# Two-layer RWKV-7 trunk with convolution branch and two half-step FFNs

A Trainium2 kernel in Tile, and a series of changes to it. Each change is traced through the code, then its result is given.

The kernel keeps the activations as a high and a low F32R part in SBUF and runs, per layer, a feed-forward block, a mixer and a second feed-forward block. `mixer` opens one SBUF pool `mp` and one PSUM pool. For each of four head groups it calls `prep_pair` twice, `scores` with `inverse`, and `scan`, which carries a state tile `sv` over eight 64-token chunks and ends in `post`. The convolution and gate work is a list of 32 closures that `filler` drains between and inside these calls. Tile derives the semaphores from tile accesses, and each tag's slots pass from one tile to the next when the earlier tile's accesses are done.

## The inputs

The reference program's inputs, by name, type and shape:

~~~text
x: float32 [1, 512, 1024]
meta_tokens: float32 [16, 1024]
ln1_g: float32 [2, 1024]
ln1_b: float32 [2, 1024]
ffn1_wg: float32 [2, 1024, 2816]
ffn1_wu: float32 [2, 1024, 2816]
ffn1_wd: float32 [2, 2816, 1024]
w_in: float32 [2, 1024, 7424]
time_mix: float32 [2, 3328]
conv_w: float32 [2, 31, 1024]
conv_b: float32 [2, 1024]
conv_ln_g: float32 [2, 1024]
conv_ln_b: float32 [2, 1024]
conv_wo: float32 [2, 1024, 1024]
w0: float32 [2, 1024]
w_up: float32 [2, 64, 1024]
a0: float32 [2, 1024]
a_up: float32 [2, 64, 1024]
g_up: float32 [2, 128, 1024]
k_k: float32 [2, 1024]
k_a: float32 [2, 1024]
r_k: float32 [2, 16, 64]
lnx_g: float32 [2, 1024]
lnx_b: float32 [2, 1024]
rwkv_wo: float32 [2, 1024, 1024]
w_out: float32 [2, 1024, 1024]
ln2_g: float32 [2, 1024]
ln2_b: float32 [2, 1024]
ffn2_wg: float32 [2, 1024, 2816]
ffn2_wu: float32 [2, 1024, 2816]
ffn2_wd: float32 [2, 2816, 1024]
ln3_g: float32 [2, 1024]
ln3_b: float32 [2, 1024]
~~~

## The kernel

This version passes the check below.

~~~python
from contextlib import ExitStack
import concourse.bass as bass
import concourse.tile as tile
from concourse import mybir
from concourse.masks import make_identity
F32 = mybir.dt.float32
F32R = mybir.dt.float32r
AF = mybir.ActivationFunctionType
ALU = mybir.AluOpType
AX = mybir.AxisListType
PSUM = bass.MemoryType.PSUM
DRAM = bass.MemoryType.DRAM
P = 128
D = 1024
KT = D // P
SEQ = 512
NM = 16
T = NM + SEQ
DEPTH = 2
F = 2816
FT = F // P
FH = FT // 2
TAPS = 31
HS = 64
C = 64
NCH = SEQ // C
LN_EPS = 1e-5
GN_EPS = 64e-5
ALPHA = (2 * DEPTH) ** 0.25
DECAY = 0.6065306597126334
WB = (2, 2)
CONV_POOL = (1, 3, 5)
VECS = ["ln1_g", "ln1_b", "conv_b", "conv_ln_g", "conv_ln_b", "w0", "a0", "k_k", "k_a",
        "r_k", "lnx_g", "lnx_b", "ln2_g", "ln2_b", "ln3_g", "ln3_b"]
class Trunk:
    def __init__(self, ctx, tc, ins, out):
        self.ctx, self.tc, self.nc, self.d, self.out = ctx, tc, tc.nc, ins, out
    def nosync(self, later, earlier):
        self.tc.add_manual_dep(
            later.ins, earlier.ins.name,
            mybir.DependencyInfo(mybir.DependencyClass.NoSync, mybir.DependencyReason.DATA),
            reason="psum accumulation group order")
    def split(self, x, hi, lo):
        self.nc.scalar.copy(hi, x)
        self.nc.vector.tensor_tensor(lo, x, hi.bitcast(F32), op=ALU.subtract)
    def wunit(self, *srcs):
        srcs = [s if isinstance(s, tuple) else (slice(0, P), s) for s in srcs]
        kt = srcs[0][1].shape[1]
        raw = self.wp.tile([P, KT, P], F32, name="w_raw", bufs=WB[0])
        hi = self.wp.tile([P, KT, P], F32R, name="w_hi", bufs=WB[1])
        lo = self.wp.tile([P, KT, P], F32R, name="w_lo", bufs=WB[1])
        for r, src in srcs:
            self.nc.sync.dma_start(out=raw[r, :kt], in_=src)
        self.split(raw[:, :kt], hi[:, :kt], lo[:, :kt])
        return hi, lo
    def halves(self, x, t0, n):
        return x[:, t0:t0 + 2 * n].rearrange("p (h n) -> p h n", h=2)
    def mac(self, pm, w, x, t0, n, nk, wk=0, xk=0, first=True, last=True):
        hi, lo = w
        xh, xl = x
        nc = self.nc
        for k in range(nk):
            for j, (a, b) in enumerate(((hi, xh), (hi, xl), (lo, xh))):
                for h in range(2):
                    s = t0 + h * n
                    nc.tensor.matmul(
                        pm[:, h, :n], a[:, wk + k, :], b[:, xk + k, s:s + n],
                        start=first and k == 0 and j == 0,
                        stop=last and k == nk - 1 and j == 2)
    def setup(self):
        nc, tc, ctx = self.nc, self.tc, self.ctx
        cp = self.cp = ctx.enter_context(tc.tile_pool(name="const", bufs=1))
        self.lp = ctx.enter_context(tc.tile_pool(name="layer", bufs=2))
        self.wp = ctx.enter_context(tc.tile_pool(name="weights", bufs=3))
        self.dp = ctx.enter_context(tc.tile_pool(name="scratch", bufs=1, space=DRAM))
        self.ident = cp.tile([P, P], F32, name="ident")
        make_identity(nc, self.ident)
        self.ones = cp.tile([P, P], F32, name="ones")
        nc.vector.memset(self.ones, 1.0 / D)
        self.bones = cp.tile([P, P], F32, name="bones")
        nc.vector.memset(self.bones, 0.0)
        for h in range(2):
            nc.vector.memset(self.bones[h * HS:(h + 1) * HS, h * HS:(h + 1) * HS], 1.0)
        self.msk = cp.tile([P, 2, C], F32, name="msk")
        nc.vector.memset(self.msk, 1.0)
        self.msk0 = cp.tile([NM, 2, NM], F32, name="msk0")
        nc.vector.memset(self.msk0, 1.0)
        for i, op in enumerate((ALU.is_gt, ALU.is_ge)):
            for h in range(2):
                m = self.msk[h * C:(h + 1) * C, i, :]
                nc.gpsimd.affine_select(out=m, in_=m, compare_op=op, fill=0.0, base=0,
                                        pattern=[[1, C]], channel_multiplier=-1)
            m = self.msk0[:, i, :]
            nc.gpsimd.affine_select(out=m, in_=m, compare_op=op, fill=0.0, base=0,
                                    pattern=[[1, NM]], channel_multiplier=-1)
        self.smask = cp.tile([P, T], F32, name="smask")
        nc.vector.memset(self.smask, 1.0)
        nc.vector.memset(self.smask[:, 0:1], 0.0)
        nc.vector.memset(self.smask[:, NM::C], 0.0)
        self.eps = cp.tile([P, 2], F32, name="eps")
        nc.vector.memset(self.eps[:, 0:1], LN_EPS)
        nc.vector.memset(self.eps[:, 1:2], GN_EPS)
        self.e1 = [cp.tile([P, T + 1], F32, name=f"e1_{i}") for i in range(2)]
        for e in self.e1:
            nc.vector.memset(e[:, 0:1], 0.0)
        self.e1i = 0
        self.xh = cp.tile([P, KT, T], F32R, name="xh")
        self.xl = cp.tile([P, KT, T], F32R, name="xl")
        self.x = (self.xh, self.xl)
    def load_x(self):
        nc, tc = self.nc, self.tc
        with tc.tile_pool(name="xin", bufs=1) as xp, \
                tc.tile_pool(name="xin_ps", bufs=3, space=PSUM) as pp:
            meta = xp.tile([NM, D], F32, name="meta")
            nc.sync.dma_start(out=meta, in_=self.d["meta_tokens"])
            xt = []
            for i in range(SEQ // P):
                t = xp.tile([P, D], F32, name=f"xt{i}")
                nc.sync.dma_start(out=t, in_=self.d["x"][0, i * P:(i + 1) * P, :])
                xt.append(t)
            for o in range(KT):
                ps = pp.tile([P, 2, 512], F32, name="ps")
                cs = slice(o * P, (o + 1) * P)
                nc.tensor.transpose(ps[:, 0, 0:NM], meta[:, cs], self.ident[:NM, :NM])
                for i in range(4):
                    t0 = NM + (i % 2) * P if i < 2 else (i % 2) * P
                    nc.tensor.transpose(ps[:, i // 2, t0:t0 + P], xt[i][:, cs], self.ident)
                for h, (a, n) in enumerate(((0, NM + 2 * P), (NM + 2 * P, 2 * P))):
                    hi = self.xh[:, o, a:a + n]
                    nc.scalar.copy(hi, ps[:, h, :n])
                    nc.vector.tensor_tensor(self.xl[:, o, a:a + n], ps[:, h, :n],
                                            hi.bitcast(F32), op=ALU.subtract)
    def layer_vectors(self, l):
        nc, tc, lp = self.nc, self.tc, self.lp
        with tc.tile_pool(name=f"vec{l}", bufs=1) as vp, \
                tc.tile_pool(name=f"vec_ps{l}", bufs=2, space=PSUM) as pp:
            nat = vp.tile([P, P], F32, name="nat")
            for i, nme in enumerate(VECS):
                src = self.d[nme][l]
                if nme == "r_k":
                    src = src.rearrange("h n -> (h n)")
                nc.sync.dma_start(out=nat[i * KT:(i + 1) * KT, :],
                                  in_=src.rearrange("(o p) -> o p", p=P))
            tmn = vp.tile([26, P], F32, name="tmn")
            nc.sync.dma_start(out=tmn, in_=self.d["time_mix"][l].rearrange("(o p) -> o p", p=P))
            cwn = vp.tile([TAPS, D], F32, name="cwn")
            nc.sync.dma_start(out=cwn, in_=self.d["conv_w"][l])
            self.vec = lp.tile([P, P], F32, name="vec")
            ps = pp.tile([P, 512], F32, name="ps")
            nc.tensor.transpose(ps[:, 0:P], nat, self.ident)
            nc.tensor.transpose(ps[:, P:P + 26], tmn, self.ident[:26, :26])
            nc.scalar.copy(self.vec, ps[:, :P])
            self.tm = lp.tile([P, 26], F32, name="tm")
            nc.scalar.copy(self.tm, ps[:, P:P + 26])
            self.omtm = lp.tile([P, 26], F32, name="omtm")
            nc.vector.tensor_scalar(self.omtm, self.tm, -1.0, 1.0, op0=ALU.mult, op1=ALU.add)
            ps = pp.tile([P, 512], F32, name="ps")
            for o in range(KT):
                nc.tensor.transpose(ps[:, o * TAPS:(o + 1) * TAPS], cwn[:, o * P:(o + 1) * P],
                                    self.ident[:TAPS, :TAPS])
            self.cw = lp.tile([P, KT, TAPS], F32, name="cw")
            nc.scalar.copy(self.cw.rearrange("p o t -> p (o t)"), ps[:, :KT * TAPS])
            self.nkk = lp.tile([P, KT], F32, name="nkk")
            nc.vector.tensor_scalar_mul(self.nkk, self.v8("k_k"), -1.0)
            self.omka = lp.tile([P, KT], F32, name="omka")
            nc.vector.tensor_scalar(self.omka, self.v8("k_a"), -1.0, 1.0,
                                    op0=ALU.mult, op1=ALU.add)
    def v8(self, name):
        i = VECS.index(name)
        return self.vec[:, i * KT:(i + 1) * KT]
    def v1(self, name, o):
        i = VECS.index(name) * KT + o
        return self.vec[:, i:i + 1]
    def layer_norm(self, y, ssum, t0, n, gname, bname, pool, psp, dst, silu=False, keep=None):
        nc = self.nc
        for h in range(2):
            s = slice(t0 + h * n, t0 + (h + 1) * n)
            yh = y[:, :, s]
            mean = psp.tile([P, 512], F32, name="st")
            nc.tensor.matmul(mean[:, :n], self.ones, ssum[:, s], start=True, stop=True)
            sq = pool.tile([P, KT, 264], F32, name="ln_sq", bufs=1)
            for g in range(2):
                ks = slice(4 * g, 4 * g + 4)
                mb = mean[:, None, :n].to_broadcast([P, 4, n])
                nc.vector.tensor_tensor(yh[:, ks], yh[:, ks], mb, op=ALU.subtract)
                nc.scalar.activation(sq[:, ks, :n], yh[:, ks], AF.Square)
            nc.vector.tensor_tensor(sq[:, 0:4, :n], sq[:, 0:4, :n], sq[:, 4:8, :n], op=ALU.add)
            nc.vector.tensor_tensor(sq[:, 0:2, :n], sq[:, 0:2, :n], sq[:, 2:4, :n], op=ALU.add)
            nc.vector.tensor_tensor(sq[:, 0, :n], sq[:, 0, :n], sq[:, 1, :n], op=ALU.add)
            var = psp.tile([P, 512], F32, name="st")
            nc.tensor.matmul(var[:, :n], self.ones, sq[:, 0, :n], start=True, stop=True)
            rstd = pool.tile([P, 264], F32, name="ln_rstd", bufs=2)
            nc.scalar.activation(rstd[:, :n], var[:, :n], AF.Sqrt, bias=self.eps[:, 0:1])
            nc.vector.reciprocal(rstd[:, :n], rstd[:, :n])
            for g in range(2):
                ks = slice(4 * g, 4 * g + 4)
                rb = rstd[:, None, :n].to_broadcast([P, 4, n])
                nc.vector.tensor_tensor(yh[:, ks], yh[:, ks], rb, op=ALU.mult)
                for o in range(4 * g, 4 * g + 4):
                    nc.scalar.activation(yh[:, o], yh[:, o], AF.Silu if silu else AF.Identity,
                                         bias=self.v1(bname, o), scale=self.v1(gname, o))
                if dst is not None:
                    self.split(yh[:, ks], dst[0][:, ks, s], dst[1][:, ks, s])
    def add_sum(self, ssum, y, o, t0, n):
        s = slice(t0, t0 + 2 * n)
        if o == 1:
            self.nc.vector.tensor_tensor(ssum[:, s], y[:, 0, s], y[:, 1, s], op=ALU.add)
        elif o > 1:
            self.nc.vector.tensor_tensor(ssum[:, s], ssum[:, s], y[:, o, s], op=ALU.add)
    def residual(self, y, o, t0, n):
        s = slice(t0, t0 + 2 * n)
        for part in self.x:
            self.nc.vector.scalar_tensor_tensor(
                y[:, o, s], part[:, o, s].bitcast(F32), ALPHA, y[:, o, s],
                op0=ALU.mult, op1=ALU.add)
    def ffn(self, l, which, t0, n, gname, bname, final=False):
        nc, tc = self.nc, self.tc
        wg = self.d[f"ffn{which}_wg"][l].rearrange("(k p) c -> p k c", p=P)
        wu = self.d[f"ffn{which}_wu"][l].rearrange("(k p) c -> p k c", p=P)
        wd = self.d[f"ffn{which}_wd"][l].rearrange("(k p) c -> p k c", p=P)
        with tc.tile_pool(name=f"ffn{l}{which}", bufs=2) as fp, \
                tc.tile_pool(name=f"ffn_ps{l}{which}", bufs=1, space=PSUM) as pp:
            y = fp.tile([P, KT, T], F32, name="y", bufs=1)
            ssum = fp.tile([P, T], F32, name="ssum", bufs=1)
            for fh in range(2):
                hh = fp.tile([P, FH, T], F32R, name="hh", bufs=1)
                hl = fp.tile([P, FH, T], F32R, name="hl", bufs=1)
                for f in range(FH):
                    fc = fh * FH + f
                    cs = slice(fc * P, (fc + 1) * P)
                    w = self.wunit(wg[:, :, cs])
                    pg = pp.tile([P, 2, 512], F32, name="mm", bufs=3)
                    self.mac(pg, w, self.x, t0, n, KT)
                    w = self.wunit(wu[:, :, cs])
                    pu = pp.tile([P, 2, 512], F32, name="mm", bufs=3)
                    self.mac(pu, w, self.x, t0, n, KT)
                    g = fp.tile([P, T], F32, name="g")
                    gv = self.halves(g, t0, n)
                    nc.scalar.activation(gv, pg[:, :, :n], AF.Silu)
                    nc.vector.tensor_tensor(gv, gv, pu[:, :, :n], op=ALU.mult)
                    s = slice(t0, t0 + 2 * n)
                    self.split(g[:, s], hh[:, f, s], hl[:, f, s])
                for o in range(KT):
                    cs = slice(o * P, (o + 1) * P)
                    pd = pp.tile([P, 2, 512], F32, name="mm", bufs=3)
                    for a, b in ((0, 6), (6, FH)):
                        w = self.wunit(wd[:, fh * FH + a:fh * FH + b, cs])
                        self.mac(pd, w, (hh, hl), t0, n, b - a, xk=a, first=a == 0, last=b == FH)
                    yv = self.halves(y[:, o, :], t0, n)
                    if fh == 0:
                        nc.scalar.mul(yv, pd[:, :, :n], 0.5)
                        self.residual(y, o, t0, n)
                    else:
                        nc.vector.scalar_tensor_tensor(yv, pd[:, :, :n], 0.5, yv,
                                                       op0=ALU.mult, op1=ALU.add)
                        self.add_sum(ssum, y, o, t0, n)
            with tc.tile_pool(name=f"ln{l}{which}", bufs=2) as np_:
                class St:
                    def tile(s_, shape, dt, name):
                        return pp.tile(shape, dt, name=name, bufs=2)
                self.layer_norm(y, ssum, t0, n, gname, bname, np_, St(),
                                None if final else self.x)
                if final:
                    self.store(y, t0, n, np_, pp)
    def store(self, y, t0, n, pool, pp):
        nc = self.nc
        for i in range(SEQ // P):
            ps = pp.tile([P, 2, 512], F32, name="mm", bufs=3)
            a = t0 + i * P
            for o in range(KT):
                nc.tensor.transpose(ps[:, o // 4, (o % 4) * P:(o % 4 + 1) * P],
                                    y[:, o, a:a + P], self.ident)
            ot = pool.tile([P, D], F32, name="ot", bufs=2)
            nc.vector.tensor_copy(ot[:, 0:512], ps[:, 0, :])
            nc.scalar.copy(ot[:, 512:1024], ps[:, 1, :])
            nc.sync.dma_start(out=self.out[0, i * P:(i + 1) * P, :], in_=ot)
    def mixer(self, l, last):
        nc, tc = self.nc, self.tc
        self.l, self.last = l, last
        self.t0, self.n = (NM, SEQ // 2) if last else (0, T // 2)
        self.w_in = self.d["w_in"][l].rearrange("(k p) c -> p k c", p=P)
        dram = lambda name, shape: self.dp.tile(shape, F32, name=f"{name}{l}")
        self.ys = dram("yscr", [D, T])
        self.cs = dram("cscr", [D, T])
        self.bs = dram("bscr", [D, T])
        self.gs = dram("gscr", [2 * D, T])
        self.ms = dram("mscr", [4, NCH * 4, C, C])
        self.ms0 = dram("mscr0", [4, 4, NM, NM])
        self.xs = dram("xscr", [4, 3, NCH * 4, 32, 32])
        self.xs0 = dram("xscr0", [4, 4, 32, 32])
        with tc.tile_pool(name=f"mix{l}", bufs=1) as mp, \
                tc.tile_pool(name=f"mix_ps{l}", bufs=1, space=PSUM) as pp:
            self.mp, self.pp = mp, pp
            self.mixer_begin()
            fill = []
            for ct in range(KT):
                fill += [lambda ct=ct: self.glu_b(ct), lambda ct=ct: self.glu_a(ct)]
            fill += [lambda o=o: self.gate(o) for o in range(2 * KT)]
            def filler(n):
                for _ in range(min(n, len(fill))):
                    fill.pop(0)()
            Q = self.prep()
            self.prep_pair(0, 0, Q)
            filler(2)
            self.prep_pair(0, 1, Q)
            self.scores(0, Q)
            for q in range(4):
                N = None
                if q < 3:
                    filler(1)
                    N = self.prep()
                    self.prep_pair(q + 1, 0, N)
                    filler(1)
                else:
                    filler(4)
                self.scan(q, Q, filler)
                if q < 3:
                    self.prep_pair(q + 1, 1, N)
                    self.scores(q + 1, N)
                Q = N
            filler(len(fill))
        self.mixer_end()
    def mm(self):
        return self.pp.tile([P, 2, 512], F32, name="mm", bufs=2)
    def proj(self, col):
        w = self.wunit(self.w_in[:, :, col * P:(col + 1) * P])
        pm = self.mm()
        self.mac(pm, w, self.x, 0, T // 2, KT)
        return pm
    def tv(self, x):
        return self.halves(x, 0, T // 2)
    def pv(self, pm):
        return pm[:, :, :T // 2]
    def token_mix(self, pm, i, out):
        nc = self.nc
        e = self.e1[self.e1i]
        self.e1i ^= 1
        nc.scalar.activation(self.halves(e, 1, T // 2), self.pv(pm), AF.Copy,
                             scale=self.tm[:, i:i + 1])
        nc.vector.scalar_tensor_tensor(self.tv(out), self.pv(pm), self.omtm[:, i:i + 1],
                                       self.tv(e[:, 0:T]), op0=ALU.mult, op1=ALU.add)
    def tmp(self, name="tmp", bufs=4, dt=F32):
        return self.mp.tile([P, T], dt, name=name, bufs=bufs)
    def mixer_begin(self):
        nc, mp = self.nc, self.mp
        z = self.tmp()
        self.token_mix(self.proj(40), 24, z)
        nc.scalar.activation(z[0:64, :], z[0:64, :], AF.Tanh)
        self.wa = (mp.tile([P, T], F32R, name="wah"), mp.tile([P, T], F32R, name="wal"))
        self.split(z, *self.wa)
        z = self.tmp()
        self.token_mix(self.proj(41), 25, z)
        nc.scalar.activation(z, z, AF.Sigmoid)
        self.sg = (mp.tile([P, T], F32R, name="sgh"), mp.tile([P, T], F32R, name="sgl"))
        self.split(z, *self.sg)
        self.sb = mp.tile([P, NCH, 4, 2 * C], F32, name="sb")
        nc.vector.memset(self.sb[32:64, :, :, 0:32], 0.0)
        self.u = []
        for i in range(2):
            u = mp.tile([P, TAPS - 1 + T], F32, name=f"cu{i}")
            nc.vector.memset(u[:, 0:TAPS - 1], 0.0)
            self.u.append(u)
    def glu_b(self, ct):
        pb = self.proj(8 + ct)
        self.glu_s = self.tmp("glus", 1)
        self.nc.scalar.activation(self.tv(self.glu_s), self.pv(pb), AF.Sigmoid)
    def glu_a(self, ct):
        nc, mp = self.nc, self.mp
        pa = self.proj(ct)
        u = self.u[ct % 2]
        nc.vector.tensor_tensor(self.halves(u, TAPS - 1, T // 2), self.pv(pa),
                                self.tv(self.glu_s), op=ALU.mult)
        a = self.t0
        acc = mp.tile([P, T], F32, name="cacc", bufs=2)
        for j in range(TAPS):
            w, x = self.cw[:, ct, j:j + 1], u[:, a + j:T + j]
            if j == 0:
                nc.scalar.activation(acc[:, a:], x, AF.Identity, scale=w,
                                     bias=self.v1("conv_b", ct))
            elif ct in CONV_POOL:
                pr = mp.tile([P, T], F32, name="cprod", bufs=1)
                nc.scalar.activation(pr[:, a:], x, AF.Copy, scale=w)
                nc.gpsimd.tensor_tensor(acc[:, a:], acc[:, a:], pr[:, a:], op=ALU.add)
            else:
                nc.vector.scalar_tensor_tensor(acc[:, a:], x, w, acc[:, a:],
                                               op0=ALU.mult, op1=ALU.add)
        nc.sync.dma_start(out=self.cs[ct * P:(ct + 1) * P, a:], in_=acc[:, a:])
    def gate(self, o):
        pg = self.proj(50 + o if o < KT else 42 + o - KT)
        s = self.tmp("glus", 1)
        self.nc.scalar.activation(self.tv(s), self.pv(pg), AF.Sigmoid)
        a = self.t0
        self.nc.sync.dma_start(out=self.gs[o * P:(o + 1) * P, a:], in_=s[:, a:])
    def prep(self):
        return {"G": [], "FB": [], "v": [],
                "pc": self.mp.tile([P, 4, NCH + 1], F32, name="pc", bufs=2)}
    def prep_pair(self, q, p, Q):
        nc, mp = self.nc, self.mp
        pc = Q["pc"]
        i = 2 * q + p
        cs = slice(i * P, (i + 1) * P)
        hi, lo = self.wunit(*((r, self.d[nme][self.l][:, None, cs])
                              for r, nme in ((slice(0, 64), "w_up"), (slice(64, P), "a_up"))))
        G = mp.tile([P, 2, 2, T], F32, name="G", bufs=3)
        FB = mp.tile([P, 2 * T], F32, name="FB", bufs=2)
        Q["G"].append(G)
        Q["FB"].append(FB)
        def lora(r0):
            pm = self.mm()
            r = slice(r0, r0 + 64)
            for j, (a, b) in enumerate(((0, 0), (0, 1), (1, 0))):
                for h in range(2):
                    nc.tensor.matmul(pm[:, h, :T // 2], (hi, lo)[a][r, 0, :],
                                     self.wa[b][r, h * (T // 2):(h + 1) * (T // 2)],
                                     start=j == 0, stop=j == 2)
            return pm
        chunks = lambda x: x[:, NM:].rearrange("p (c t) -> p c t", t=C)
        kp = self.tmp("kp", 1)
        self.token_mix(self.proj(16 + 8 + i), 8 + i, kp)
        sq = self.tmp()
        nc.scalar.activation(sq, kp, AF.Square, scale=self.v1("k_k", i))
        pw = lora(0)
        cum = self.tmp()
        nc.scalar.activation(self.tv(cum), self.pv(pw), AF.Sigmoid, bias=self.v1("w0", i))
        pa = lora(64)
        a = self.tmp("a", 1)
        nc.scalar.activation(self.tv(a), self.pv(pa), AF.Sigmoid, bias=self.v1("a0", i))
        nc.vector.tensor_tensor_scan(cum, self.smask, cum, 0.0, op0=ALU.mult, op1=ALU.add)
        tr = self.sm("tr")
        for j in range(4):
            nc.tensor.matmul(tr[:, 2 * j:2 * j + 2], sq[:, NM + j * P:NM + (j + 1) * P],
                             self.bones[:, ::HS], start=True, stop=True)
        nc.tensor.matmul(tr[0:NM, 8:10], sq[:, 0:NM], self.bones[:, ::HS], start=True, stop=True)
        rs = mp.tile([P, 10], F32, name="rs", bufs=1)
        rx = mp.tile([P, 4, 2, HS], F32, name="rx", bufs=1)
        rx0 = mp.tile([NM, 2, HS], F32, name="rx0", bufs=1)
        for np_, c0, c1, x in ((P, 0, 8, rx.rearrange("p j h v -> p (j h) v")),
                               (NM, 8, 10, rx0)):
            s = rs[0:np_, c0:c1]
            nc.scalar.activation(s, tr[0:np_, c0:c1], AF.Sqrt)
            nc.vector.tensor_scalar_max(s, s, 1e-12)
            nc.vector.reciprocal(s, s)
            nc.vector.tensor_copy(x, s[:, :, None].to_broadcast([np_, c1 - c0, HS]))
        pn = self.mm()
        for j in range(4):
            nc.tensor.transpose(pn[:, 0, j * P:(j + 1) * P], rx[:, j], self.ident)
        nc.tensor.transpose(pn[:, 1, 0:NM], rx0, self.ident[:NM, :NM])
        nk = self.tmp()
        for o, x, y in ((nk[:, NM:], kp[:, NM:], pn[:, 0, :]),
                        (nk[:, :NM], kp[:, :NM], pn[:, 1, 0:NM])):
            nc.vector.scalar_tensor_tensor(o, x, self.nkk[:, i:i + 1], y,
                                           op0=ALU.mult, op1=ALU.mult)
        pi = mp.tile([P, 1 + NM + NCH * (C + 1)], F32, name="pi", bufs=1)
        nc.vector.memset(pi[:, 0:1], 1.0)
        nc.vector.memset(pi[:, NM + 1::C + 1], 1.0)
        pim = pi[:, NM + 1:].rearrange("p (c t) -> p c t", t=C + 1)
        nc.scalar.activation(pi[:, 1:NM + 1], cum[:, 0:NM], AF.Exp, scale=-DECAY)
        nc.scalar.activation(pim[:, :, 1:], chunks(cum), AF.Exp, scale=-DECAY)
        pinv = self.tmp("pinv", 1)
        nc.scalar.activation(pinv, cum, AF.Exp, scale=DECAY)
        for h in range(2):
            nc.vector.tensor_copy(pc[HS:P, 2 * p + h, :], pi[h * HS:(h + 1) * HS, NM::C + 1])
        def decayed(out, x, shift):
            nc.vector.tensor_tensor(out[:, 0:NM], x[:, 0:NM], pi[:, shift:shift + NM],
                                    op=ALU.mult)
            nc.vector.tensor_tensor(chunks(out), chunks(x), pim[:, :, shift:shift + C],
                                    op=ALU.mult)
        r = self.tmp("r", 1)
        self.token_mix(self.proj(16 + i), i, r)
        k2 = self.tmp("k2", 1)
        nc.vector.tensor_scalar(k2, a, self.v1("k_a", i), self.omka[:, i:i + 1],
                                op0=ALU.mult, op1=ALU.add)
        nc.vector.tensor_tensor(k2, kp, k2, op=ALU.mult)
        nc.vector.scalar_tensor_tensor(a, nk, -1.0, a, op0=ALU.mult, op1=ALU.mult)
        decayed(G[:, 1, 0, :], nk, 0)
        decayed(G[:, 1, 1, :], r, 1)
        nc.sync.dma_start(out=G[HS:P, 0], in_=G[0:HS, 1])
        fm = FB[:, 2 * NM:].rearrange("p (c f t) -> p c f t", f=2, t=C)
        for f, x in enumerate((k2, a)):
            nc.vector.tensor_tensor(FB[:, f * NM:(f + 1) * NM], x[:, :NM], pinv[:, :NM],
                                    op=ALU.mult)
            nc.vector.tensor_tensor(fm[:, :, f, :], chunks(x), chunks(pinv), op=ALU.mult)
        v = self.tmp("v", 3)
        self.token_mix(self.proj(16 + 16 + i), 16 + i, v)
        Q["v"].append(v)
        nc.vector.tensor_tensor(r, r, k2, op=ALU.mult)
        rk = mp.tile([P, P], F32, name="rk", bufs=1)
        nc.vector.tensor_scalar_mul(rk, self.bones, self.v1("r_k", i))
        pn = self.mm()
        for h in range(2):
            nc.tensor.matmul(pn[:, h, :T // 2], rk,
                             r[:, h * (T // 2):(h + 1) * (T // 2)], start=True, stop=True)
        bon = self.tmp()
        nc.vector.tensor_tensor(self.tv(bon), self.tv(v), self.pv(pn), op=ALU.mult)
        nc.sync.dma_start(out=self.bs[i * P:(i + 1) * P, :], in_=bon)
    def sm(self, name):
        return self.pp.tile([P, 512], F32, name=name, bufs=1)
    def sc(self):
        return self.pp.tile([P, 2, 512], F32, name="sc", bufs=1)
    def scores(self, q, Q):
        nc, mp = self.nc, self.mp
        G, FB, SB = Q["G"], Q["FB"], self.sb
        tr = self.sm("tr")
        for p in range(2):
            for f in range(2):
                nc.tensor.transpose(tr[0:NM, f * 256 + p * P:f * 256 + (p + 1) * P],
                                    FB[p][:, f * NM:(f + 1) * NM], self.ident)
        kb0 = mp.tile([P, 512], F32, name="gh", bufs=2)[0:NM]
        nc.scalar.copy(kb0, tr[0:NM, :])
        Q["kb0"] = kb0.rearrange("p (f h v) -> p f h v", f=2, h=4)
        ps = self.sc()
        p0 = ps[0:NM, :, 0:4 * 2 * NM].rearrange("a e (p f x) -> a e p f x", p=2, f=2)
        for p in range(2):
            for e in range(2):
                r = slice(HS * e, HS * e + HS)
                for f in range(2):
                    nc.tensor.matmul(p0[:, e, p, f, :], FB[p][r, f * NM:(f + 1) * NM],
                                     G[p][r, 1, :, 0:NM], start=True, stop=True)
        s0 = Q["s0"] = mp.tile([NM, 2, 2, 2, 2, NM], F32, name="s0", bufs=1)
        for e in range(2):
            nc.vector.tensor_tensor(s0[:, e].rearrange("a p f g t -> a (p f) g t"),
                                    ps[0:NM, e, 0:4 * 2 * NM]
                                    .rearrange("a (x g t) -> a x g t", g=2, t=NM),
                                    self.msk0[:, None].to_broadcast([NM, 4, 2, NM]), op=ALU.mult)
            nc.sync.dma_start(out=self.ms0[q, e::2].rearrange("h j t -> j h t"),
                              in_=s0[:, e, :, 1, 0, :])
        for c in range(NCH):
            cs = slice(NM + c * C, NM + (c + 1) * C)
            fs = slice(2 * cs.start, 2 * cs.stop)
            tr = self.sm("tr")
            for p in range(2):
                nc.tensor.transpose(tr[:, p * P:(p + 1) * P], FB[p][:, fs], self.ident)
            nc.scalar.copy(SB[:, c, :, C:2 * C], tr[:, 0:256].rearrange("p (h v) -> p h v", h=4))
            ps = self.sc()
            for p in range(2):
                for e in range(2):
                    r = slice(HS * e, HS * e + HS)
                    nc.tensor.matmul(ps[:, e, p * P:(p + 1) * P], FB[p][r, fs],
                                     G[p][r, 1, :, cs], start=True, stop=True)
            pv = ps[:, :, 0:2 * P].rearrange("a e (p f t) -> a e p f t", p=2, f=2)
            mt = mp.tile([P, 2, 2, C], F32, name="mt", bufs=2)
            nc.scalar.copy(mt[C:P].rearrange("a p e t -> a e p t"), pv[C:P, :, :, 0, :])
            nc.sync.dma_start(out=self.ms[q, 4 * c:4 * c + 4].rearrange("h j t -> j h t"),
                              in_=mt[C:P].rearrange("a p e t -> a (p e) t"))
            sv = SB[C:P, c, :, 0:C].rearrange("a (p e) t -> a e p t", p=2)
            nc.vector.tensor_tensor(sv, pv[C:P, :, :, 1, :],
                                    self.msk[C:P, None, None, 1, :].to_broadcast([C, 2, 2, C]),
                                    op=ALU.mult)
            for p in range(2):
                nc.vector.tensor_tensor(G[p][0:C, :, :, cs], pv[0:C, :, p],
                                        self.msk[0:C, None].to_broadcast([C, 2, 2, C]),
                                        op=ALU.mult)
        self.inverse(q, Q)
    def inverse(self, q, Q):
        nc, mp = self.nc, self.mp
        N = NCH * 4
        SB = self.sb
        b4 = lambda name: mp.tile([P, N, 32], F32, name="b4", bufs=4)
        M, X = b4("M"), b4("X")
        nc.vector.memset(M[2 * N:96], 0.0)
        for b in range(2):
            nc.sync.dma_start(out=M[b * N:(b + 1) * N],
                              in_=self.ms[q, :, 32 * b:32 * b + 32, 32 * b:32 * b + 32])
        nc.sync.dma_start(out=M[2 * N:2 * N + 4, 0:NM, 0:NM], in_=self.ms0[q])
        L = 2 * N + 4
        nc.vector.memset(X[:L], 0.0)
        nc.vector.memset(X[:L].rearrange("s t i -> s (t i)")[:, 0::33], 1.0)
        for j in range(31):
            w = 31 - j
            t = mp.tile([96, 256], F32, name="sub", bufs=1)
            tv = t[:L, 0:w * (j + 1)].rearrange("s (t i) -> s t i", t=w)
            nc.vector.tensor_tensor(tv, M[:L, j, j + 1:, None].to_broadcast([L, w, j + 1]),
                                    X[:L, j, None, 0:j + 1].to_broadcast([L, w, j + 1]),
                                    op=ALU.mult)
            nc.vector.tensor_tensor(X[:L, j + 1:, 0:j + 1], X[:L, j + 1:, 0:j + 1], tv, op=ALU.add)
        XT = b4("XT")
        nc.scalar.copy(XT[:L], X[:L].rearrange("s t i -> s i t"))
        nc.sync.dma_start(out=self.xs[q, 0], in_=X[0:N])
        nc.sync.dma_start(out=self.xs[q, 1:3].rearrange("b s i t -> (b s) i t"), in_=XT[0:2 * N])
        nc.sync.dma_start(out=self.xs0[q], in_=XT[2 * N:L])
        d1 = b4("d1")
        nc.sync.dma_start(out=d1[0:32], in_=self.xs[q, 0].rearrange("s t i -> t s i"))
        xt0 = Q["xt0"] = mp.tile([NM, 4, NM], F32, name="xt0", bufs=1)
        nc.sync.dma_start(out=xt0, in_=self.xs0[q, :, 0:NM, 0:NM].rearrange("s i t -> i s t"))
        sv = SB[:, :, :, 0:C].rearrange("p c h t -> p (c h) t")
        for b in range(2):
            nc.sync.dma_start(out=sv[32 * b:32 * b + 32, :, 32 * b:32 * b + 32],
                              in_=self.xs[q, 1 + b].rearrange("s i t -> i s t"))
        mz = b4("mz")
        nc.sync.dma_start(out=mz[0:32], in_=self.ms[q, :, 0:32, 32:64].rearrange("s j t -> j s t"))
        pz = self.sc()
        for g in range(2):
            ps = pz[:, g, :]
            for s in range(16):
                k = g * 16 + s
                nc.tensor.matmul(ps[32:64, s * 32:(s + 1) * 32], mz[0:32, k, :], d1[0:32, k, :],
                                 start=True, stop=True)
            nc.scalar.copy(mz[32:64, g * 16:(g + 1) * 16, :],
                           ps[32:64].rearrange("p (s t) -> p s t", t=32))
        pz = self.sc()
        for g in range(2):
            ps = pz[:, g, :]
            for s in range(16):
                k = g * 16 + s
                nc.tensor.matmul(ps[0:32, s * 32:(s + 1) * 32], mz[32:64, k, :],
                                 sv[32:64, k, 32:64], start=True, stop=True)
            nc.scalar.copy(sv[0:32, g * 16:(g + 1) * 16, 32:64],
                           ps[0:32].rearrange("p (s t) -> p s t", t=32))
    def scan(self, q, Q, filler):
        nc, mp = self.nc, self.mp
        G, SB, pc = Q["G"], self.sb, Q["pc"]
        hc = lambda x: x.rearrange("p (h v) -> p h v", h=4)
        def new_state():
            return mp.tile([P, 4, HS], F32, name="sv", bufs=2)
        tr = self.sm("tr")
        for p in range(2):
            nc.tensor.transpose(tr[0:NM, p * P:(p + 1) * P], Q["v"][p][:, 0:NM], self.ident)
        v0 = mp.tile([NM, 4, HS], F32, name="v0", bufs=1)
        nc.scalar.copy(v0, hc(tr[0:NM, 0:256]))
        s0, xt0, kb0 = Q["s0"], Q["xt0"], Q["kb0"]
        ch = self.sm("ch")
        for h in range(4):
            nc.tensor.matmul(ch[0:NM, h * HS:(h + 1) * HS], s0[:, h % 2, h // 2, 0, 0, :],
                             v0[:, h, :], start=True, stop=True)
        u0 = mp.tile([P, 4, HS], F32, name="ls", bufs=2)[0:NM]
        nc.scalar.copy(u0, hc(ch[0:NM, 0:256]))
        ch = self.sm("ch")
        for h in range(4):
            nc.tensor.matmul(ch[0:NM, h * HS:(h + 1) * HS], xt0[:, h, :], u0[:, h, :],
                             start=True, stop=True)
        sa0 = mp.tile([P, 4, HS], F32, name="ls", bufs=2)[0:NM]
        nc.scalar.copy(sa0, hc(ch[0:NM, 0:256]))
        ch = self.sm("ch")
        self.pairs([(ch[HS:P, h * HS:(h + 1) * HS], kb0[:, 0, h, :], v0[:, h, :],
                     kb0[:, 1, h, :], sa0[:, h, :]) for h in range(4)])
        sv = new_state()
        nc.vector.tensor_tensor(sv[HS:P], hc(ch[HS:P, 0:256]),
                                pc[HS:P, :, 0:1].to_broadcast([HS, 4, HS]), op=ALU.mult)
        y0 = None
        if not self.last:
            ch = self.sm("ch")
            self.pairs([(ch[0:NM, h * HS:(h + 1) * HS], s0[:, h % 2, h // 2, 0, 1, :], v0[:, h, :],
                         s0[:, h % 2, h // 2, 1, 1, :], sa0[:, h, :]) for h in range(4)])
            y0 = mp.tile([NM, 1, 4, HS], F32, name="y0", bufs=1)
            nc.scalar.copy(y0[:, 0], hc(ch[0:NM, 0:256]))
        ysb = mp.tile([P, NCH * 4, 32], F32, name="b4", bufs=4)
        ysb = ysb.rearrange("p a b -> p (a b)").rearrange("p (m h v) -> p m h v", m=4, h=4)
        for c in range(NCH):
            cs = slice(NM + c * C, NM + (c + 1) * C)
            hs = lambda h, w=C: slice(h * w, (h + 1) * w)
            gh = mp.tile([P, 512], F32, name="gh", bufs=2)
            tr = self.sm("tr")
            for h in range(4):
                nc.tensor.transpose(tr[0:C, hs(h, P)], G[h // 2][:, h % 2, 0, cs], self.ident)
            nc.scalar.copy(gh[0:C], tr[0:C])
            tr = self.sm("tr")
            for p in range(2):
                nc.tensor.transpose(tr[0:C, hs(p, P)], Q["v"][p][:, cs], self.ident)
            nc.scalar.copy(sv[0:C], hc(tr[0:C, 0:256]))
            ps = self.sc()
            for h in range(4):
                nc.tensor.matmul(ps[C:P, 0, hs(h, P)], SB[0:C, c, h, 0:C], gh[0:C, hs(h, P)],
                                 start=True, stop=True)
            nc.scalar.copy(gh[C:P], ps[C:P, 0, :])
            for h in range(4):
                nc.tensor.matmul(ps[:, 1, hs(h, P)], gh[C:P, hs(h, P)], SB[C:P, c, h, :],
                                 start=True, stop=True)
            z = ps[:, 1, :].rearrange("p (h f t) -> p h f t", h=4, f=2)
            ls = mp.tile([P, 4, HS], F32, name="ls", bufs=2)
            if c + 1 < NCH:
                nc.vector.tensor_tensor(ls[0:C], z[0:C, :, 1, :], SB[0:C, c, :, C:2 * C],
                                        op=ALU.add)
                nc.vector.tensor_tensor(ls[C:P], z[C:P, :, 1, :],
                                        self.ident[C:P, None, C:P].to_broadcast([C, 4, C]),
                                        op=ALU.add)
            for p in range(2):
                g = G[p][:, :, 1, cs]
                nc.vector.tensor_tensor(g, z[:, 2 * p:2 * p + 2, 0, :], g, op=ALU.add)
            ch = self.sm("ch")
            nsv = None
            if c + 1 < NCH:
                for h in range(4):
                    nc.tensor.matmul(ch[HS:P, hs(h)], ls[:, h, :], sv[:, h, :],
                                     start=True, stop=True)
                nsv = new_state()
                nc.vector.tensor_tensor(nsv[HS:P], hc(ch[HS:P, 0:256]),
                                        pc[HS:P, :, c + 1:c + 2].to_broadcast([HS, 4, HS]),
                                        op=ALU.mult)
            ro = C * (c % 2)
            for h in range(4):
                nc.tensor.matmul(ch[ro:ro + C, 256 + h * HS:256 + (h + 1) * HS],
                                 G[h // 2][:, h % 2, 1, cs], sv[:, h, :], start=True, stop=True)
            nc.scalar.copy(ysb[ro:ro + C, c // 2], hc(ch[ro:ro + C, 256:512]))
            sv = nsv
            filler(1)
        self.post(q, Q, ysb, y0)
    def pairs(self, items):
        prev = None
        for out, a1, b1, a2, b2 in items:
            m = self.nc.tensor.matmul(out, a1, b1, start=True, stop=False)
            if prev is not None:
                self.nosync(m, prev)
            prev = self.nc.tensor.matmul(out, a2, b2, start=False, stop=True)
            self.nosync(prev, m)
    def group_norm(self, y, np_, m):
        nc, mp = self.nc, self.mp
        g = 4 * m
        yv = y.rearrange("p m h v -> p (m h) v")
        st = mp.tile([P, 16], F32, name="gn_st", bufs=2)
        sq = mp.tile([P, NCH * 4, 32], F32, name="b4", bufs=4)
        sq = sq.rearrange("p a b -> p (a b)").rearrange("p (g v) -> p g v", v=HS)
        sb = st[:np_, :g, None].to_broadcast([np_, g, HS])
        nc.vector.reduce_sum(st[:np_, :g], yv, axis=AX.X)
        nc.vector.tensor_scalar_mul(st[:np_, :g], st[:np_, :g], 1.0 / HS)
        nc.vector.tensor_tensor(yv, yv, sb, op=ALU.subtract)
        nc.scalar.activation(sq[:np_, :g], yv, AF.Square)
        nc.vector.reduce_sum(st[:np_, :g], sq[:np_, :g], axis=AX.X)
        nc.scalar.activation(st[:np_, :g], st[:np_, :g], AF.Sqrt, scale=1.0 / HS,
                             bias=self.eps[:np_, 1:2])
        nc.vector.reciprocal(st[:np_, :g], st[:np_, :g])
        nc.vector.tensor_tensor(yv, yv, sb, op=ALU.mult)
    def post(self, q, Q, ysb, y0):
        nc, mp = self.nc, self.mp
        self.group_norm(ysb, P, NCH // 2)
        if y0 is not None:
            self.group_norm(y0, NM, 1)
        graw = mp.tile([P, 2, P], F32, name="graw", bufs=1)
        ghi = mp.tile([P, 2, P], F32R, name="ghi", bufs=1)
        glo = mp.tile([P, 2, P], F32R, name="glo", bufs=1)
        nc.sync.dma_start(out=graw, in_=self.d["g_up"][self.l][:, q * 2 * P:(q + 1) * 2 * P]
                          .rearrange("r (o c) -> r o c", o=2))
        self.split(graw, ghi, glo)
        for p in range(2):
            i = 2 * q + p
            bon = self.tmp("bon", 1)
            yf = self.tmp("yf", 1)
            a = self.t0
            nc.sync.dma_start(out=bon[:, a:], in_=self.bs[i * P:(i + 1) * P, a:])
            for g, (b, e) in enumerate(((a, NM + 2 * P), (NM + 2 * P, T))):
                pt = self.sm("tr")
                if g == 0 and y0 is not None:
                    nc.tensor.transpose(pt[:, 0:NM], y0[:, 0, 2 * p:2 * p + 2, :],
                                        self.ident[:NM, :NM])
                for j in range(2):
                    o = NM + (2 * g + j) * P - b
                    nc.tensor.transpose(pt[:, o:o + P], ysb[:, 2 * g + j, 2 * p:2 * p + 2, :],
                                        self.ident)
                nc.scalar.activation(yf[:, b:e], pt[:, 0:e - b], AF.Identity,
                                     bias=self.v1("lnx_b", i), scale=self.v1("lnx_g", i))
                nc.vector.tensor_tensor(yf[:, b:e], yf[:, b:e], bon[:, b:e], op=ALU.add)
                pg = self.sc()[:, 0, :]
                for j, (w, x) in enumerate(((ghi, 0), (ghi, 1), (glo, 0))):
                    nc.tensor.matmul(pg[:, 0:e - b], w[:, p, :], self.sg[x][:, b:e],
                                     start=j == 0, stop=j == 2)
                nc.vector.tensor_tensor(yf[:, b:e], yf[:, b:e], pg[:, 0:e - b], op=ALU.mult)
            nc.sync.dma_start(out=self.ys[i * P:(i + 1) * P, a:], in_=yf[:, a:])
    def mixer_end(self):
        nc, tc, l = self.nc, self.tc, self.l
        t0, n = self.t0, self.n
        s = slice(t0, t0 + 2 * n)
        with tc.tile_pool(name=f"join{l}", bufs=1) as jp, \
                tc.tile_pool(name=f"join_ps{l}", bufs=1, space=PSUM) as pp:
            big = lambda: jp.tile([P, KT, T], F32, name="big", bufs=2)
            parts = lambda: (jp.tile([P, KT, T], F32R, name="bh", bufs=2),
                             jp.tile([P, KT, T], F32R, name="bl", bufs=2))
            class St:
                def tile(s_, shape, dt, name):
                    return pp.tile(shape, dt, name=name, bufs=2)
            def mm():
                return pp.tile([P, 2, 512], F32, name="mm", bufs=3)
            def gated(g0, wname, x, h, first):
                wo = self.d[wname][l].rearrange("(k p) c -> p k c", p=P)
                for o in range(KT):
                    g = jp.tile([P, T], F32, name="g", bufs=3)
                    nc.sync.dma_start(out=g[:, s], in_=self.gs[(g0 + o) * P:(g0 + o + 1) * P, s])
                    w = self.wunit(wo[:, :, o * P:(o + 1) * P])
                    po = mm()
                    self.mac(po, w, x, t0, n, KT)
                    gv, hv = self.halves(g, t0, n), self.halves(h[:, o, :], t0, n)
                    if first:
                        nc.vector.tensor_tensor(hv, gv, po[:, :, :n], op=ALU.mult)
                    else:
                        nc.vector.tensor_tensor(gv, gv, po[:, :, :n], op=ALU.mult)
                        nc.vector.tensor_tensor(hv, hv, gv, op=ALU.add)
            yr = parts()
            yrv = self.ys.rearrange("(o p) t -> p o t", p=P)
            for o in range(KT):
                raw = jp.tile([P, T], F32, name="yraw", bufs=2)
                nc.sync.dma_start(out=raw[:, s], in_=yrv[:, o, s])
                self.split(raw[:, s], yr[0][:, o, s], yr[1][:, o, s])
            h = big()
            gated(0, "rwkv_wo", yr, h, True)
            cv = big()
            ssum = jp.tile([P, T], F32, name="ssum", bufs=1)
            csv = self.cs.rearrange("(o p) t -> p o t", p=P)
            for o in range(KT):
                nc.sync.dma_start(out=cv[:, o, s], in_=csv[:, o, s])
                self.add_sum(ssum, cv, o, t0, n)
            yc = parts()
            self.layer_norm(cv, ssum, t0, n, "conv_ln_g", "conv_ln_b", jp, St(), yc, silu=True)
            gated(KT, "conv_wo", yc, h, False)
            hp = parts()
            for o in range(KT):
                self.split(h[:, o, s], hp[0][:, o, s], hp[1][:, o, s])
            y = big()
            wo = self.d["w_out"][l].rearrange("(k p) c -> p k c", p=P)
            ssum = jp.tile([P, T], F32, name="ssum", bufs=1)
            for o in range(KT):
                w = self.wunit(wo[:, :, o * P:(o + 1) * P])
                po = mm()
                self.mac(po, w, hp, t0, n, KT)
                nc.scalar.copy(self.halves(y[:, o, :], t0, n), po[:, :, :n])
                self.residual(y, o, t0, n)
                self.add_sum(ssum, y, o, t0, n)
            self.layer_norm(y, ssum, t0, n, "ln2_g", "ln2_b", jp, St(), self.x)
    def run(self, stages=None):
        self.setup()
        self.load_x()
        for l in range(DEPTH):
            last = l == DEPTH - 1
            self.layer_vectors(l)
            if stages is None or "f1" in stages:
                self.ffn(l, 1, 0, T // 2, "ln1_g", "ln1_b")
            if stages is None or "m" in stages:
                self.mixer(l, last)
            t0, n = (NM, SEQ // 2) if last else (0, T // 2)
            self.ffn(l, 2, t0, n, "ln3_g", "ln3_b", final=last)
_INS = ["x", "meta_tokens", "ln1_g", "ln1_b", "ffn1_wg", "ffn1_wu", "ffn1_wd", "w_in",
        "time_mix", "conv_w", "conv_b", "conv_ln_g", "conv_ln_b", "conv_wo", "w0", "w_up",
        "a0", "a_up", "g_up", "k_k", "k_a", "r_k", "lnx_g", "lnx_b", "rwkv_wo", "w_out",
        "ln2_g", "ln2_b", "ffn2_wg", "ffn2_wu", "ffn2_wd", "ln3_g", "ln3_b"]
def kernel(**inputs):
    import numpy as _np
    import concourse.bacc as _bacc
    from concourse.bass_utils import run_bass_kernel_spmd as _run
    nc = _bacc.Bacc("TRN2", target_bir_lowering=False, num_devices=1)
    arrays, aps = {}, {}
    for name in _INS:
        a = _np.ascontiguousarray(inputs[name])
        arrays[f"in_{name}_dram"] = a
        aps[name] = nc.dram_tensor(f"in_{name}_dram", a.shape, mybir.dt.from_np(a.dtype),
                                   kind="ExternalInput").ap()
    out = nc.dram_tensor("out_0_dram", (1, SEQ, D), F32, kind="ExternalOutput").ap()
    with tile.TileContext(nc) as tc, ExitStack() as ctx:
        Trunk(ctx, tc, aps, out).run()
    r = _run(nc, [arrays], core_ids=[0])
    return r.results[0]["out_0_dram"]
~~~

## The check

Each version is built for the chip and then run in the instruction-level simulator with its race detector on. The run must end, and the outputs must be finite and agree with the reference within bounds. A version can fail by a data race (a PSUM bank conflict among them), a semaphore race, a deadlock, NaN or inf, wrong values, a read of memory that it has not written, or a refusal by the build. The simulator fills memory that was never written with NaN and refuses most reads of bytes that still belong to an earlier tile. Tile gives a tile its slot at its first write; tiles of one tag take their slots in the order in which the code first writes them, while other ready work may be reordered; a deadlock over slots is found when the kernel is built.

## Change 1, to the kernel above

~~~diff
--- before.py
+++ after.py
@@ -357,7 +357,7 @@
         nc.vector.memset(self.sb[32:64, :, :, 0:32], 0.0)
         self.u = []
         for i in range(2):
-            u = mp.tile([P, TAPS - 1 + T], F32, name=f"cu{i}")
+            u = mp.tile([P, TAPS - 1 + T], F32, name=f"u{i}")
             nc.vector.memset(u[:, 0:TAPS - 1], 0.0)
             self.u.append(u)
     def glu_b(self, ct):
@@ -615,7 +615,8 @@
         tr = self.sm("tr")
         for p in range(2):
             nc.tensor.transpose(tr[0:NM, p * P:(p + 1) * P], Q["v"][p][:, 0:NM], self.ident)
-        v0 = mp.tile([NM, 4, HS], F32, name="v0", bufs=1)
+        m16 = lambda name: mp.tile([NM, 4, HS], F32, name=name, bufs=1)
+        v0 = m16("v0")
         nc.scalar.copy(v0, hc(tr[0:NM, 0:256]))
         s0, xt0, kb0 = Q["s0"], Q["xt0"], Q["kb0"]
         ch = self.sm("ch")
@@ -628,7 +629,7 @@
         for h in range(4):
             nc.tensor.matmul(ch[0:NM, h * HS:(h + 1) * HS], xt0[:, h, :], u0[:, h, :],
                              start=True, stop=True)
-        sa0 = mp.tile([P, 4, HS], F32, name="ls", bufs=2)[0:NM]
+        sa0 = m16("sa0")
         nc.scalar.copy(sa0, hc(ch[0:NM, 0:256]))
         ch = self.sm("ch")
         self.pairs([(ch[HS:P, h * HS:(h + 1) * HS], kb0[:, 0, h, :], v0[:, h, :],
~~~

The change renames the two convolution input tiles in `mixer_begin` from `cu{i}` to `u{i}`, and in `scan` allocates `v0` and `sa0` through a helper `m16`, moving `sa0` from the `ls` ring to its own single-buffer tag. Two things are to be checked: whether no other tile in `mp` carries the tag `u0` or `u1`, and whether the pools open together still fit in SBUF with `sa0` added.

A tile's tag in `mp` comes from `name=`. `mixer_begin` now names `u0` and `u1`. The other `u0` is a Python variable in `scan`, `u0 = mp.tile([P, 4, HS], F32, name="ls", bufs=2)[0:NM]`, whose tag is `ls`. The convolution inputs have their tags to themselves, so `glu_a` keeps `self.u[ct % 2]` through its last call.

Rounded up to 32 bytes per partition, `const` takes 42,400 bytes, `layer` 3,648 and `weights` 24,576, together 70,624. In `mp`, 38 widths of `T` make 80,256 bytes, `sb` and `b4` 32,768, and the small tags 27,904, together 140,928. `sa0` adds 4 × 64 × 4 = 1,024. The sum is 212,576, below the about 208 KiB (224 KiB less 16 KiB of descriptor scratch) that the Trainium skill, "SBUF — State Buffer", leaves usable.

`v0` keeps its tag and size. The single `sa0` buffer is read by at most eight matmuls of `pairs`, which need nothing from the next group, so its slot frees before the next copy.

Verdict: it passes the check.

Result: the version passed the check.

## Change 2, on top of change 1

~~~diff
--- before.py
+++ after.py
@@ -629,7 +629,7 @@
         for h in range(4):
             nc.tensor.matmul(ch[0:NM, h * HS:(h + 1) * HS], xt0[:, h, :], u0[:, h, :],
                              start=True, stop=True)
-        sa0 = m16("sa0")
+        sa0 = mp.tile([P, 4, HS], F32, name="ls", bufs=2)[0:NM]
         nc.scalar.copy(sa0, hc(ch[0:NM, 0:256]))
         ch = self.sm("ch")
         self.pairs([(ch[HS:P, h * HS:(h + 1) * HS], kb0[:, 0, h, :], v0[:, h, :],
~~~

The change allocates `sa0` in `scan` from the two-slot `ls` ring again instead of from its own `m16` tag. Two things are to be checked: whether every read of `sa0` by the `pairs` calls comes before the chunk loop writes an `ls` tile into its slot, and whether the tags `u0` and `u1` are used in `mp` only by the convolution inputs in `self.u`.

In one group the two-slot `ls` ring takes `u0`, then `sa0`, then one tile for each of chunks 0 to 6; the tile of chunk 7 is never written. `u0` is last read by the four matmuls with `xt0`, so its slot serves chunk 0. Chunk 1 needs the slot of `sa0`, which is released when the matmuls of both `pairs` calls have read it. Those read `kb0`, `s0`, `v0` and `sa0`, and their `ch` tiles come before every chunk's `ch` in that one-slot ring. No `ls` tile of the chunk loop feeds them, so the wait ends and the reads are complete before the overwrite.

`mixer_begin` names its tiles `f"u{i}"`, giving tags `u0` and `u1`. In `scan` the variable `u0` carries `name="ls"`, and `m16` is called only with `"v0"`. The two convolution inputs are alone in their tags and stay valid for all eight `glu_a` calls. With `sa0` in a ring that already exists, `mp` holds 140,928 bytes, which with 70,624 for the other pools fits in 208 KiB.

Verdict: it passes the check.

Result: the version passed the check.

## Change 3, on top of change 1

~~~diff
--- before.py
+++ after.py
@@ -357,7 +357,7 @@
         nc.vector.memset(self.sb[32:64, :, :, 0:32], 0.0)
         self.u = []
         for i in range(2):
-            u = mp.tile([P, TAPS - 1 + T], F32, name=f"u{i}")
+            u = mp.tile([P, TAPS - 1 + T], F32, name=f"cu{i}")
             nc.vector.memset(u[:, 0:TAPS - 1], 0.0)
             self.u.append(u)
     def glu_b(self, ct):
@@ -623,7 +623,7 @@
         for h in range(4):
             nc.tensor.matmul(ch[0:NM, h * HS:(h + 1) * HS], s0[:, h % 2, h // 2, 0, 0, :],
                              v0[:, h, :], start=True, stop=True)
-        u0 = mp.tile([P, 4, HS], F32, name="ls", bufs=2)[0:NM]
+        u0 = m16("u0")
         nc.scalar.copy(u0, hc(ch[0:NM, 0:256]))
         ch = self.sm("ch")
         for h in range(4):
~~~

The change names the convolution input tiles `cu{i}` again and moves `u0` in `scan` from the `ls` ring to its own single-buffer tag through `m16`. Two things are to be checked: whether the pools open together fit in SBUF with both `u0` and `sa0` held apart from `ls`, and whether the tag `u0` names no tile in `mp` that must stay live across `scan`.

The pools open around `mp` are `const`, `layer` and `weights`. With tiles rounded up to 32 bytes per partition they hold 42,400, 3,648 and 24,576 bytes, together 70,624. The Trainium skill, "SBUF — State Buffer", gives 224 KiB less 16 KiB of descriptor scratch, that is 212,992 bytes, so at most 142,368 remain for `mp`.

In `mp`, 38 widths of `T` at 2,112 bytes make 80,256, `sb` and `b4` 32,768, and the small tags without `u0` and `sa0` 27,904, together 140,928. The `ls` ring stays at two slots of 1,024, since its chunk tiles remain. `m16("u0")` and `m16("sa0")` each add 4 × 64 × 4 = 1,024 bytes, because 16 partitions still reserve those bytes on all 128. The pool needs 142,976 bytes, at least 608 more than remain.

The convolution inputs are named `cu0` and `cu1`, so tag `u0` names only the tile of `scan`, and no longer-lived tile shares it. The build cannot place the pool that `with tc.tile_pool(name=f"mix{l}", bufs=1) as mp` opens.

Verdict: the build refuses it.

Result: the version was refused by the build.

~~~text
ValueError: Not enough space for pool "mix0" with 139.625 kb per partition, max_allocated=0 in MemoryType.SB. There was 138.875 kb per partition left
  Pool allocated at kernel.py:291
  line 845, in kernel: with tile.TileContext(nc) as tc, ExitStack() as ctx:
~~~

## Change 4, to the kernel above

~~~diff
--- before.py
+++ after.py
@@ -505,9 +505,8 @@
             for f in range(2):
                 nc.tensor.transpose(tr[0:NM, f * 256 + p * P:f * 256 + (p + 1) * P],
                                     FB[p][:, f * NM:(f + 1) * NM], self.ident)
-        kb0 = mp.tile([P, 512], F32, name="gh", bufs=2)[0:NM]
-        nc.scalar.copy(kb0, tr[0:NM, :])
-        Q["kb0"] = kb0.rearrange("p (f h v) -> p f h v", f=2, h=4)
+        kb0 = Q["kb0"] = mp.tile([NM, 2, 4, HS], F32, name="kb0", bufs=1)
+        nc.scalar.copy(kb0.rearrange("p f h v -> p (f h v)"), tr[0:NM, :])
         ps = self.sc()
         p0 = ps[0:NM, :, 0:4 * 2 * NM].rearrange("a e (p f x) -> a e p f x", p=2, f=2)
         for p in range(2):
~~~

The change moves `kb0` in `scores` from a slot of the `gh` ring to its own single-buffer tile of shape `[NM, 2, 4, HS]`. Two things are to be checked: whether every read of `kb0` in `scan` for one group comes before `scores` writes it for the next, and whether the pools open together fit in SBUF with the `kb0` buffer added.

`scores(q, Q)` writes `kb0`, and the first `pairs` call of `scan(q, Q, filler)` reads it in eight matmuls. `mixer` calls `self.scores(q + 1, N)` after `self.scan(q, Q, filler)`, and the next tile of tag `kb0` gets the single slot only when those matmuls are done. None of them needs the next group's `kb0`, so the first place holds.

The new tag is 2 × 4 × 64 floats wide, 2,048 bytes on every partition although only 16 are used. The `gh` ring keeps both its 2,048-byte slots for the chunk tiles, so nothing is given back. `mp` held 140,928 bytes: 80,256 in 38 widths of `T`, 32,768 in `sb` and `b4`, and 27,904 in the small tags. It now needs 142,976.

`const`, `layer` and `weights` hold 42,400 + 3,648 + 24,576 = 70,624 bytes. Of the 212,992 that the Trainium skill, "SBUF — State Buffer", leaves after the descriptor scratch, at most 142,368 remain. The pool is at least 608 bytes too large and cannot be placed.

Verdict: the build refuses it.

Result: the version was refused by the build.

~~~text
ValueError: Not enough space for pool "mix0" with 139.625 kb per partition, max_allocated=0 in MemoryType.SB. There was 138.875 kb per partition left
  Pool allocated at kernel.py:291
  line 843, in kernel: with tile.TileContext(nc) as tc, ExitStack() as ctx:
~~~

## Change 5, on top of change 2

~~~diff
--- before.py
+++ after.py
@@ -623,7 +623,7 @@
         for h in range(4):
             nc.tensor.matmul(ch[0:NM, h * HS:(h + 1) * HS], s0[:, h % 2, h // 2, 0, 0, :],
                              v0[:, h, :], start=True, stop=True)
-        u0 = mp.tile([P, 4, HS], F32, name="ls", bufs=2)[0:NM]
+        u0 = m16("u0")
         nc.scalar.copy(u0, hc(ch[0:NM, 0:256]))
         ch = self.sm("ch")
         for h in range(4):
~~~

The change moves `u0` in `scan` from the `ls` ring to a single-buffer tile tagged `u0` through `m16`, while `sa0` stays in `ls`. Two things are to be checked: whether `sa0` keeps its `ls` slot until both `pairs` calls have read it, and whether any other tile in `mp` tagged `u0` has had its last use before `scan` first writes this one.

The `ls` ring now takes `sa0`, then the chunk tiles. Chunk 0 takes the other slot, and chunk 1 waits until both `pairs` calls have read `sa0`. Those matmuls need no chunk tile, so this place holds.

`mixer_begin` names the first convolution input `u0`, and that tag has one slot. Its last reader is `glu_a(6)`, the 14th filler. Two fillers are called before `scores(0)`, two before `scan(0)` and eight inside it, so `glu_a(6)` is written after `scan(0)`, whose own `u0` wants the held slot.

`glu_a(6)` needs a `mm` tile from `proj`, and `mm` tiles are first written in code order, behind the last `pn` of `prep_pair(1, 1)`. That `pn` reads `r` after `nc.vector.tensor_tensor(r, r, k2, op=ALU.mult)`, which must follow `decayed(G[:, 1, 1, :], r, 1)`. This writes the fourth `G` of three slots. The first `G` frees only after the chunk products of `scan(0)`, which need `sv`, made from `sa0`, made from `u0`. Each waits on the next, and the circle closes.

Verdict: it deadlocks.

Result: the version deadlocked.

~~~text
DeadlockException: Deadlock detected!
Tile graw_10574 (needed by I-10577, InstDMACopy from kernel.py::731) is waiting for a slot of tag 'graw' (without tag= or offset=, a tile's tag is its name) of pool 'mix0' (bufs=1); all of that tag's slots are held by graw_8732.
Tile ghi_8733 (needed by I-8736, InstTensorCopy from kernel.py::44) is waiting for a slot of tag 'ghi' (without tag= or offset=, a tile's tag is its name) of pool 'mix0' (bufs=1); all of that tag's slots are held by ghi_6831.
Tile bon_6861 (needed by I-6863, InstDMACopy from kernel.py::739) is waiting for a slot of tag 'bon' (without tag= or offset=, a tile's tag is its name) of pool 'mix0' (bufs=1); all of that tag's slots are held by bon_6836.
[cut]
~~~

## Change 6, on top of change 1

~~~diff
--- before.py
+++ after.py
@@ -505,9 +505,8 @@
             for f in range(2):
                 nc.tensor.transpose(tr[0:NM, f * 256 + p * P:f * 256 + (p + 1) * P],
                                     FB[p][:, f * NM:(f + 1) * NM], self.ident)
-        kb0 = mp.tile([P, 512], F32, name="gh", bufs=2)[0:NM]
-        nc.scalar.copy(kb0, tr[0:NM, :])
-        Q["kb0"] = kb0.rearrange("p (f h v) -> p f h v", f=2, h=4)
+        kb0 = Q["kb0"] = mp.tile([NM, 2, 4, HS], F32, name="kb0", bufs=1)
+        nc.scalar.copy(kb0.rearrange("p f h v -> p (f h v)"), tr[0:NM, :])
         ps = self.sc()
         p0 = ps[0:NM, :, 0:4 * 2 * NM].rearrange("a e (p f x) -> a e p f x", p=2, f=2)
         for p in range(2):
~~~

The change moves `kb0` in `scores` from the `gh` ring to its own single-buffer tile, in a version where `sa0` already has a tag of its own. Two things are to be checked: whether the pools open together fit in SBUF with both `kb0` and `sa0` added, and whether `scan` finishes reading one group's `kb0` before `scores` writes the next group's.

In the version it starts from, `mp` holds 38 widths of `T` (80,256 bytes), `sb` and `b4` (32,768), the small tags (27,904) and `sa0` (1,024), together 141,952 bytes per partition. `const`, `layer` and `weights` take 42,400 + 3,648 + 24,576 = 70,624. SBUF offers 224 KiB less 16 KiB of descriptor scratch, 212,992 bytes, so at most 416 are free.

The new `kb0` is `[NM, 2, 4, HS]`, which is 512 floats or 2,048 bytes, reserved on all 128 partitions. The `gh` ring is still declared with `bufs=2` for the chunk tiles in `scan`, so it keeps its 4,096 bytes. `mp` grows to 144,000 bytes against at most 142,368 available, an excess of at least 1,632.

The reads of `kb0` all stand in the first `pairs` call of `scan`. `mixer` calls `self.scores(q + 1, N)` only after `self.scan(q, Q, filler)`, and the slot passes on when those reads are done, so the order is sound. The pool itself has no room, and the build refuses it.

Verdict: the build refuses it.

Result: the version was refused by the build.

~~~text
ValueError: Not enough space for pool "mix0" with 140.625 kb per partition, max_allocated=0 in MemoryType.SB. There was 138.875 kb per partition left
  Pool allocated at kernel.py:291
  line 844, in kernel: with tile.TileContext(nc) as tc, ExitStack() as ctx:
~~~
